# A change to a kernel

A Trainium2 kernel in Tile for eight cores. Each change is traced through the code before it is run; then its result is given, and at the end why.

## The inputs

From the reference program:

~~~python
D_MODEL = 2048
BATCH = 1
SEQ = 512
DEPTH = 1
DIFF_HEADS = 4
DIFF_QK_DIM = 64
DIFF_V_DIM = 2 * DIFF_QK_DIM
DIFF_WIDTH = DIFF_HEADS * DIFF_V_DIM
DIFF_QK_COLS = DIFF_HEADS * 2 * DIFF_QK_DIM
SWA_Q_HEADS = 8
SWA_KV_HEADS = 2
SWA_GROUP = SWA_Q_HEADS // SWA_KV_HEADS
SWA_HEAD_DIM = 64
SWA_WINDOW = 128
SWA_WIDTH = SWA_Q_HEADS * SWA_HEAD_DIM
SWA_KV_COLS = SWA_KV_HEADS * SWA_HEAD_DIM
RWKV_HEADS = 16
RWKV_HEAD_DIM = 64
RWKV_WIDTH = RWKV_HEADS * RWKV_HEAD_DIM
DECAY_LORA = 96
ICLR_LORA = 96
GATE_LORA = 256
RWKV_COLS = 3 * RWKV_WIDTH + DECAY_LORA + ICLR_LORA + GATE_LORA
MIX_WIDTH = DIFF_WIDTH + SWA_WIDTH + RWKV_WIDTH
IN_COLS = 2 * DIFF_QK_COLS + DIFF_WIDTH + SWA_WIDTH + 2 * SWA_KV_COLS + RWKV_COLS
FFN_HIDDEN = (8 * D_MODEL + 3 * 256 - 1) // (3 * 256) * 256
ALIBI_HEADS = DIFF_HEADS + SWA_Q_HEADS
Q_BLOCK = 128
NORM_EPS = 1e-5
RWKV_GN_EPS = 64e-5
NEG_INF = -1e30
kernel_name = 'hybrid_diffattn_swa_sink_rwkv7_swiglu'
~~~

The reference program's inputs, by name, type and shape, before any split over the cores:

~~~text
x: bfloat16 [1, 512, 2048]
attn_norm_g: bfloat16 [1, 2048]
w_in: bfloat16 [1, 2048, 5824]
diff_lambda: bfloat16 [1, 4, 64]
diff_subln_g: bfloat16 [1, 128]
swa_sinks: bfloat16 [1, 8]
rwkv_mu: bfloat16 [1, 3520]
rwkv_w0: bfloat16 [1, 1024]
rwkv_w2: bfloat16 [1, 96, 1024]
rwkv_a0: bfloat16 [1, 1024]
rwkv_a2: bfloat16 [1, 96, 1024]
rwkv_g2: bfloat16 [1, 256, 1024]
rwkv_k_k: bfloat16 [1, 1024]
rwkv_k_a: bfloat16 [1, 1024]
rwkv_r_k: bfloat16 [1, 16, 64]
rwkv_ln_w: bfloat16 [1, 1024]
rwkv_ln_b: bfloat16 [1, 1024]
w_out: bfloat16 [1, 2048, 2048]
ffn_norm_g: bfloat16 [1, 2048]
w_gate_up: bfloat16 [1, 2048, 11264]
w_down: bfloat16 [1, 5632, 2048]
final_norm_g: bfloat16 [2048]
~~~

## The kernel

This version passes the check below. Parts that the changes do not touch are left out, as marked.

~~~python
import collections
import contextlib
import functools
import ml_dtypes
import numpy as np
import concourse.bass as bass
from concourse import mybir
BF = mybir.dt.bfloat16
F32 = mybir.dt.float32
ALU = mybir.AluOpType
ACT = mybir.ActivationFunctionType
AX = mybir.AxisListType
GROUP = [list(range(8))]
C0 = float(np.exp(-0.5))
RW0 = 2304
SYNC = mybir.DependencyInfo(mybir.DependencyClass.Sync, mybir.DependencyReason.DATA)
def input_shard_spec():
# ... lines 18 to 27 left out
    for n in ("w2", "a2", "g2"):
        spec["rwkv_" + n] = (None, None, eight)
    return spec
def _constants():
    i = np.arange(128)
    j = np.arange(64)
# ... lines 34 to 36 left out
    ident = np.eye(128)
    parts = [
# ... lines 39 to 46 left out
        np.ones((128, 128)),
    ]
    pack = np.concatenate(parts, axis=1).astype(ml_dtypes.bfloat16)
    sel = np.zeros((128, 8, 128))
    for q in range(8):
        for p in range(16):
            sel[p::16, q, p * 8 + q] = 1.0
    sel = sel.reshape(128, 1024).astype(ml_dtypes.bfloat16)
    samep = ((i[:, None] // 8) == (i[None, :] // 8)).astype(np.float32)
    idx = np.arange(1, 13)
    m = 2.0 ** (-8.0 * idx / 12)
    di = np.arange(2, 12, 3)
    si = np.setdiff1d(np.arange(12), di)
    bias = np.zeros((8, 128, 2, 1024), np.float32)
    keys = np.concatenate([np.arange(256), np.arange(512)])[None, :]
    slot = (np.arange(768) >= 256)[None, :]
# ... lines 63 to 69 stand in the diff
                np.where((d2 >= 0) & (d2 < 128), -m[si[r]] * d2, -1e30),
            ],
            axis=1,
        ).astype(np.float32)
        hi = full.astype(ml_dtypes.bfloat16).astype(np.float32)
        bias[r, :, 0] = hi
        bias[r, :, 1] = np.where(full < -1e29, 0.0, full - hi)
    bias = bias.reshape(1024, 2048).astype(ml_dtypes.bfloat16)
    return pack, sel, samep, bias
def kernel(tc, ins, outs):
    nc = tc.nc
    pid = nc.partition_id()
    pack, selc, fpack, biasc = _constants()
    cpk = nc.inline_tensor(pack, name="cpk")
    csl = nc.inline_tensor(selc, name="csl")
    cfp = nc.inline_tensor(fpack, name="cfp")
    cbi = nc.inline_tensor(biasc, name="cbi")
    st = contextlib.ExitStack()
    v, s, g, te = nc.vector, nc.scalar, nc.gpsimd, nc.tensor
    x = ins["x"]
    w_in = ins["w_in"]
    W0 = st.enter_context(tc.sbuf_pool(name="W0", bufs=1, side="left"))
    PS = st.enter_context(tc.psum_pool(name="PS", bufs=1))
    NB = {"u": 3, "f": 2, "t": 1, "l": 2}
    def bank(dt=F32, shape=(128, 512), tag="u"):
        return PS.tile(list(shape), dt, name="bank" + tag, tag="bank" + tag, bufs=NB[tag])
    flip = [0]
    def evac(out, in_):
        flip[0] ^= 1
        if flip[0]:
            v.tensor_copy(out, in_)
        else:
            s.copy(out, in_)
    def after(dma, trig):
        tc.add_manual_dep(dma.ins, trig.ins.name, SYNC, reason="turn on the DMA engines")
# ... lines 105 to 108 left out
    same64 = cb[:, 128:256]
    id64 = cb[:, 256:320]
    up2 = cb[:, 320:448]
# ... lines 112 to 118 left out
    def flat(name, off=0, n=128):
        return ins[name][:].flatten()[bass.ds(off, n)].rearrange("(p a) -> p a", a=1)
    v.memset(pcm[:], 0.0)
    nc.scalar.dma_start(out=pcm[0:56, 3:4], in_=flat("rwkv_mu", pid * 56 + 3072, 56))
    for n in (1, 0, 2):
        nc.scalar.dma_start(out=pcm[:, n : n + 1], in_=flat("rwkv_mu", pid * 128 + 1024 * n))
    nc.scalar.dma_start(out=cb[:, 128:768], in_=cpk[:, 128:768])
    xts = []
    for tb in range(4):
        nc.sync.dma_start(out=wd[:, tb, :], in_=x[0, tb * 128 : (tb + 1) * 128, :])
        xts.append(wd[:, tb, :])
    stP1 = contextlib.ExitStack()
    P1 = stP1.enter_context(tc.sbuf_pool(name="P1", bufs=1, side="right"))
    stP2 = contextlib.ExitStack()
    heads = (slice(0, 64), slice(64, 128))
    mixd = w0t("mixd", [128, 8, 2, 128])
    mixs = w0t("mixs", [128, 4, 512])
    w_o = w0t("w_o", [128, 16, 256])
    xs = w0t("xs", [128, 4, 256])
    bias = w0t("bias", [128, 2, 1024])
    rsb = w0t("rsb", [128, 512], F32)
# ... lines 140 to 143 left out
    dc = w0t("dc", [128, 32], F32)
    pc = w0t("pc", [128, 32], F32)
    pcb = w0t("pcb", [128, 14])
    pcl = w0t("pcl", [128, 6])
    pcf = w0t("pcf", [128, 6], F32)
    mixr = w0t("mixr", [128, 8, 512], tag="wide")
    P2 = stP2.enter_context(tc.sbuf_pool(name="P2", bufs=1, side="left"))
    xT = [P1.tile([128, 4, 512], BF, name="xT%d" % i) for i in range(4)]
    def wtile(off, n):
        return w_in[0, :, bass.ds(off, n)].rearrange("(c p) n -> p c n", p=128)
    def wt(name):
        return P1.tile([128, 16, 128], BF, name=name)
    wsqk_t, wva_t, wdk_t, wdq_t = wt("wsqk_t"), wt("wva_t"), wt("wdk_t"), wt("wdq_t")
    wv_t, wr_t, wk_t, wl_t = wt("wv_t"), wt("wr_t"), wt("wk_t"), wt("wl_t")
    hd = pid // 2
    half = pid % 2
    kvh = pid // 4
    pc_late = [(4, "r_k"), (5, "ln_w"), (6, "ln_b")]
    for n, nm in ((2, "k_k"), (0, "w0"), (1, "a0"), (3, "k_a")):
        g.dma_start(out=pcb[:, 5 + n : 6 + n], in_=flat("rwkv_" + nm))
    v.memset(wl_t[:, :, 56:64], 0.0)
# ... lines 165 to 171 stand in the diff
    v.memset(dc[:, 19:20], -0.5)
    v.memset(dc[:, 20:28], -0.5)
    mhalf = dc[:, 19:20]
    mhalf8 = dc[:, 20:28]
    v.memset(onesf[:], 1.0)
    scanm = P2.tile([128, 512], BF, name="scanm")
    v.memset(scanm[:], 1.0)
    v.memset(scanm[:].rearrange("p (c t) -> p c t", t=64)[:, :, 0:1], 0.0)
    v.tensor_copy(identf, ident)
    pcA = w0t("pcA", [128, 16], F32)
    pst = bank(BF, (128, 1024))
    te.transpose(pst[:, 0:16], prowA[:], ident[0:16, 0:16])
    v.tensor_copy(pcA[:], pst[:, 0:16])
    def spread(out, col, n, m):
        ps = bank(tag="l")
        w = 128 // m
        for c in range(n):
            for j in range(m):
                te.matmul(ps[j * w : j * w + w, c * 128 : c * 128 + 128],
                          lhsT=col(c, j).to_broadcast([128, w]), rhs=identf, start=True, stop=True)
        if out is not None:
            v.tensor_copy(out, ps[:])
        return ps
    ss4 = w0t("ss4", [128, 4], F32)
    for tb in range(4):
        junk = P2.tile([128, 2048], BF, name="junk", tag="pT")
        for c4 in range(4):
            pt = bank(BF, (128, 4, 128), tag="u" if c4 % 2 else "f")
# ... lines 200 to 216 stand in the diff
    with tc.issue_after(powi.ins):
        for n, nm in pc_late:
            g.dma_start(out=pcl[:, 2 + n - 4 : 3 + n - 4], in_=flat("rwkv_" + nm))
        g.dma_start(out=pcl[:, 5:6], in_=flat("diff_subln_g"))
        for m in range(2):
            g.dma_start(out=pcl[:, m : m + 1], in_=flat("ffn_norm_g", m * 128))
    with tc.issue_after(lastmul.ins):
        v.tensor_copy(pc[:, 2:5], pcm[:, 0:3])
        v.tensor_copy(pc[:, 13:14], pcm[:, 3:4])
        v.tensor_scalar(dc[:, 0:3], pc[:, 2:5], -1.0, 1.0, op0=ALU.mult, op1=ALU.add)
        v.tensor_scalar(dc[:, 3:4], pc[:, 13:14], -1.0, 1.0, op0=ALU.mult, op1=ALU.add)
    ffn_g = [pcf[:, m : m + 1] for m in range(2)]
    mu = [pc[:, 2 + i : 3 + i] for i in range(3)] + [pc[:, 13:14]]
    kk_c, ka_c = pc[:, 7:8], pc[:, 8:9]
    rk_c, lnw_c, lnb_c, g08 = [pcf[:, 2 + i : 3 + i] for i in range(4)]
    om = [dc[:, i : i + 1] for i in range(4)]
    w0h, a0h = dc[:, 4:5], dc[:, 5:6]
    c2, c1 = dc[:, 6:7], dc[:, 7:8]
    queue = collections.deque()
    def fill(us):
        while queue and us > 0:
            cost, fn = queue.popleft()
            fn()
            us -= cost
    def proj_parts(w, done, parts=4, cost=1.05):
        state = {}
        def part(i):
            if i == 0:
                state["ps"] = bank(tag="f")
            n = 16 // parts
            for c in range(i * n, i * n + n):
                te.matmul(state["ps"][:], lhsT=w[:, c, :], rhs=xT[c // 4][:, c % 4, :], start=(c == 0), stop=(c == 15))
            if i == parts - 1:
                done(state["ps"])
        return [(cost, functools.partial(part, i)) for i in range(parts)]
    def run(parts):
        for _, fn in parts:
            fn()
    tms = [P2.tile([128, 513], F32, name="tm%d" % i) for i in range(2)]
# ... lines 256 to 287 stand in the diff
        trig = cc.last_trigger
        cc.wait_inc(cc.sems[0], inc, acquire=[lall])
    lora_dst = {}
    for nm, n in (("w2", 2), ("a2", 3), ("g2", 5)):
        lora_dst[nm] = P2.tile([56, n, 128], BF, name=nm + "p")
        g.memset(lora_dst[nm][:], 0.0)
    def lora_rows(nm, slot0, first, count):
        done = 0
        while done < count:
            j = first + done
            slot, p = j // 56, j % 56
            n = min(56 - p, count - done)
            nc.sync.dma_start(
                out=lora_dst[nm][p : p + n, slot - slot0, :], in_=ins["rwkv_" + nm][0, done : done + n, :]
            )
# ... lines 303 to 335 stand in the diff
        ps = bank()
# ... lines 337 to 410 stand in the diff
        stt = P2.tile([128, 8], F32, name="stt", bufs=8)
        if sink is None:
            v.tensor_reduce(stt[:, 1:2], ps[:, 0:w], axis=AX.X, op=ALU.max, negate=True)
        else:
            v.tensor_reduce(stt[:, 0:1], ps[:, 0:w], axis=AX.X, op=ALU.max)
# ... lines 416 to 442 stand in the diff
    def values():
        pt = bank(BF, (128, 8, 128), tag="t")
# ... lines 445 to 451 stand in the diff
    oss = P2.tile([128, 4], F32, name="oss")
    od = P2.tile([128, 2, 128], BF, name="od")
    def d_out(qb):
        r0, r1 = got["d", qb, 0][1], got["d", qb, 1][1]
        po = bank(tag="f")
        for c in range(2):
            for kb in range(NK[qb]):
                te.matmul(po[:, c * 128 : c * 128 + 128], lhsT=pT[:, kb, qb * 2 + c, :], rhs=vvd[:, kb, :],
                          start=(kb == 0), stop=(kb == NK[qb] - 1))
        v.tensor_mul(r1[:, 6:7], r1[:, 5:6], nlam)
# ... lines 462 to 473 stand in the diff
        s.activation(od[:], pt[:], ACT.Copy, scale=g08)
        with tc.collective(replica_groups=GROUP, shared_outs=[mixd[:]], sems=1, stream="attention") as cc:
            inc = cc.remote_dma_broadcast_einops(
                mixd[:].rearrange("p r a b -> p r (a b)"), od[:].rearrange("p a b -> p (a b)"), remote_sem=cc.sems[0],
                repeat="R p f -> S p R f",
            )
            cc.wait_inc(cc.sems[0], inc, acquire=[mixd[:]])
    qTs = P2.tile([64, 512], BF, name="qTs")
    kTs = P2.tile([64, 512], BF, name="kTs")
    def s_qk(ps):
        v.scalar_tensor_tensor(qTs[:], ps[0:64, :], 0.125, rsb[0:64, :], op0=ALU.mult, op1=ALU.mult)
        v.tensor_mul(kTs[:], ps[64:128, :], rsb[64:128, :])
    pTs = P2.tile([128, 2, 512], BF, name="pTs")
    osw = P2.tile([64, 512], BF, name="osw")
# ... lines 488 to 498 stand in the diff
            qs = slice(qb * 128, qb * 128 + 128)
            kbs = [0] if qb == 0 else [qb - 1, qb]
            for i, kb in enumerate(kbs):
                te.matmul(po[0:64, qs], lhsT=vvs[:, kb, :], rhs=pTs[:, i, qs], start=(i == 0), stop=(i == len(kbs) - 1))
        s.copy(osw[:], po[0:64, :])
        with tc.collective(replica_groups=GROUP, shared_outs=[mixs[:]], sems=1, stream="window") as cc:
            inc = cc.remote_dma_broadcast_einops(
# ... lines 506 to 545 stand in the diff
    def grid(fn, tag="u"):
        ps = bank(F32, (128, 8, 64), tag)
        for h in heads:
            for c in range(8):
                fn(ps, h, c)
        return ps
    def pair(l, r):
        return grid(
            lambda ps, h, c: te.matmul(
# ... lines 555 to 565 stand in the diff
    def tokens(src, dst):
        pt = bank(BF, (128, 8, 64))
# ... lines 568 to 574 stand in the diff
            ps = bank(F32, (128, 4, 128))
            for h in heads:
# ... lines 577 to 631 stand in the diff
    pN = grid(
        lambda ps, h, c: build(ps, h, c, [(Bn[h, c, :], GW[h, c, 64:128]), (Kn[h, c, :], Vn[h, c, :])]), tag="l"
    )
    MT = unit("MT")
    psM = grid(lambda ps, h, c: te.matmul(ps[h, c, :], lhsT=GW[h, c, 0:64], rhs=Bn[h, c, :], start=True, stop=True))
    v.tensor_add(MT[:], psM[:], bc8(id64))
    psH = grid(lambda ps, h, c: te.matmul(ps[h, c, :], lhsT=GW[h, c, 0:64], rhs=MB[h, c, :], start=True, stop=True))
    HT = unit("HT")
    v.tensor_add(HT[:], psH[:], c64(ar[:, 1, :]))
# ... lines 641 to 675 stand in the diff
            )
    def finish_mix(c0, n):
        pt = bank(BF, (128, 4, 64))
        for i in range(n):
            for h in heads:
                te.transpose(pt[h, i, :], yn[h, c0 + i, :], ident[h, h])
        t = slice(c0 * 64, (c0 + n) * 64)
        v.scalar_tensor_tensor(
            bon[:, t], pt[:, 0:n, :].rearrange("p a b -> p (a b)"), lnw_c, bon[:, t], op0=ALU.mult, op1=ALU.add
        )
        v.tensor_mul(ymix[:, t], bon[:, t], gT[:, t])
    S = None
    for c in range(8):
        if c < 7 and c:
            for h in heads:
                te.matmul(pN[h, c, :], lhsT=MT[h, c, :], rhs=S[h, :], start=False, stop=True, skip_group_check=True)
        if c:
            for h in heads:
                te.matmul(psY[h, c, :], lhsT=HT[h, c, :], rhs=S[h, :], start=False, stop=True, skip_group_check=True)
        if c < 7:
            S = P2.tile([128, 64], BF, name="S%d" % c)
            s.activation(S[:], pN[:, c, :], ACT.Copy, scale=Ep[:, c, 64:65])
# ... lines 698 to 708 stand in the diff
        cc.wait_inc(cc.sems[0], inc, acquire=[mixr[:]])
    fill(1000)
    stP1.close()
    stM.close()
    wo = ins["w_out"]
    after(nc.sync.dma_start(out=w_o[:, 0:4, :], in_=wo[0, 0:512, :].rearrange("(c p) n -> p c n", p=128)), trig)
    for R in range(8):
        after(
            nc.sync.dma_start(
                out=w_o[R * 16 : (R + 1) * 16, 4:8, :],
                in_=wo[0, 512 + R * 64 : 512 + (R + 1) * 64, :].rearrange("(k p) n -> p k n", p=16),
            ),
            trig,
        )
    after(nc.sync.dma_start(out=w_o[:, 8:16, :], in_=wo[0, 1024:2048, :].rearrange("(c p) n -> p c n", p=128)), trig)
    after(
        nc.sync.dma_start(out=xs[:], in_=x[0, :, bass.ds(pid * 256, 256)].rearrange("(t p) n -> p t n", p=128)), trig
    )
    g.memset(wd[64:128, 5, :], 0.0)
    after(nc.sync.dma_start(out=wd[:, 0:5, :], in_=ins["w_down"][0, 0:640, :].rearrange("(c p) n -> p c n", p=128)), trig)
    after(nc.sync.dma_start(out=wd[0:64, 5, :], in_=ins["w_down"][0, 640:704, :]), trig)
    W3 = st.enter_context(tc.sbuf_pool(name="W3", bufs=1, side="right", reuse_waits="tile"))
    wgu = ins["w_gate_up"]
    after(nc.sync.dma_start(out=samep, in_=cfp[:, :]), trig)
    wg4 = [W3.tile([128, 4, 1408], BF, name="wg%d" % i) for i in range(4)]
    for i in (3, 2, 1, 0):
        src = wgu[0, i * 512 : (i + 1) * 512, :].rearrange("(c p) n -> p c n", p=128)
# ... lines 736 to 742 stand in the diff
        mc = slice(m * 128, m * 128 + 128)
        for tb in range(4):
# ... lines 745 to 756 stand in the diff
    P3 = st.enter_context(tc.sbuf_pool(name="P3", bufs=1, side="left", reuse_waits="tile"))
    x2s = [P3.tile([128, 512], BF, name="x2s%d" % m) for m in range(2)]
    hxs = [P3.tile([128, 512], BF, name="hxs%d" % m) for m in range(2)]
    hx = [P3.tile([128, 8, 512], BF, name="hx%d" % m) for m in range(2)]
    sqs = [P3.tile([128, 512], BF, name="sqs%d" % m) for m in range(2)]
    ssm = P3.tile([1, 512], F32, name="ssm")
    ssa = P3.tile([8, 512], F32, name="ssa")
    for m in range(2):
        mc = slice(m * 128, m * 128 + 128)
        for c in range(8, 16):
            te.matmul(pso[m][:], lhsT=w_o[:, c, mc], rhs=srcs[c], start=False, stop=(c == 15), skip_group_check=True)
        s.activation(hxs[m][:], pso[m][:], ACT.Copy, scale=ffn_g[m])
        v.tensor_copy(x2s[m][:], pso[m][:])
        s.activation(sqs[m][:], pso[m][:], ACT.Square)
    pq = bank()
    for m in range(2):
        te.matmul(pq[0:1, :], lhsT=ones[:, 0:1], rhs=sqs[m][:], start=(m == 0), stop=(m == 1))
    v.tensor_copy(ssm[:], pq[0:1, :])
    with tc.collective(replica_groups=GROUP, shared_outs=[hx[0][:], hx[1][:], ssa[:]], sems=3) as cc:
        incs = []
        for m in range(2):
            incs.append(
                cc.remote_dma_broadcast_einops(hx[m][:], hxs[m][:], remote_sem=cc.sems[m], repeat="R p f -> S p R f")
            )
        incs.append(cc.remote_dma_broadcast_einops(ssa[:], ssm[:], remote_sem=cc.sems[2], repeat="R p f -> S (R p) f"))
# ... lines 782 to 784 left out
        trig = cc.last_trigger
    x2n = P3.tile([128, 4, 2, 128], BF, name="x2n")
    for m in range(2):
        pt = bank(BF, (128, 4, 128))
        for tb in range(4):
            te.transpose(pt[:, tb, :], x2s[m][:, tb * 128 : tb * 128 + 128], ident)
        evac(x2n[:, :, m, :], pt[:])
    rst = P3.tile([128, 512], F32, name="rst")
    rsx = P3.tile([128, 8], F32, name="rsx")
    def ffn_rstd():
        pr = bank(tag="t")
        for c in range(4):
            te.matmul(pr[:, c : c + 1], lhsT=ssa[:, c * 128 : c * 128 + 128], rhs=onesf[:], start=True, stop=True)
        v.tensor_scalar(rsx[:, 0:4], pr[:, 0:4], 1.0 / 2048, 1e-5, op0=ALU.mult, op1=ALU.add)
        g.tensor_tensor(rsx[:, 4:8], rsx[:, 0:4], mhalf8[:, 0:4], op=ALU.pow)
        spread(rst[:], lambda c, j: rsx[:, 4 + c : 5 + c], 4, 1)
    sel = P3.tile([128, 1024], BF, name="sel")
    after(nc.sync.dma_start(out=sel[:], in_=csl[:, :]), trig)
# ... lines 803 to 819 left out
    order = [(m, R) for m in range(2) for R in range(8)]
    rot = [0]
    def gate(off):
        ps = bank(tag="uuuffl"[rot[0] % 6])
# ... lines 824 to 838 left out
    ps = gate(640)
# ... lines 840 to 844 left out
    def down(tb):
# ... lines 846 to 853 left out
        inc = cc.remote_dma_broadcast_einops(
            rcv[tb][:], D[tb][:], remote_sem=cc.sems[tb], rearrange="R (S p) f -> S (R p) f"
        )
        cc.wait_inc(cc.sems[tb], inc, acquire=[rcv[tb][:]])
    def finish(tb):
        ps = bank(tag="f")
# ... lines 860 to 865 left out
        pt = bank(tag="f")
# ... lines 867 to 871 left out
        inc = cc.remote_dma_broadcast_einops(fin[tb][:], fo[:], remote_sem=cc.sems[4 + tb], repeat="R p f -> S p R f")
        cc.wait_inc(cc.sems[4 + tb], inc, acquire=[fin[tb][:]])
# ... lines 874 to 887 left out
~~~

## The check

Each version is built for the chip and then run in the instruction-level simulator with its race detector on. The run must end, and the outputs must be finite and agree with the reference within bounds. A version can fail by a data race, a semaphore race, a deadlock, NaN or inf, wrong values, a read of memory that it has not written, or a refusal by the build. The simulator fills memory that was never written with NaN and refuses most reads of bytes that still belong to an earlier tile. Tile gives a tile its slot at its first write; tiles of one tag take their slots in the order in which the code first writes them, while other ready work may be reordered; a deadlock over slots is found when the kernel is built. The race detector takes semaphore waits and drains, with what follows from them, as order. Queue order serves between TensorE's matmuls and transposes, except in the row-tile case below; on another engine it does not order a compute instruction's write after an earlier compute instruction's read, whatever the distance. It also counts as data races, when nothing orders them, two engines on one PSUM bank and 32-partition quadrant, reads included; two matmuls from different row tiles of one tiling mode into one bank and quadrant; and two Pool instructions in which different Q7 cores both read or both write the same 16 partitions, the cores being counted from each operand's start partition. A wait on an engine's compute instruction covers its earlier compute instructions. Most reads of SBUF or PSUM bytes last written under another tensor's name are refused, padding included.

## Change 1, to the kernel above

~~~diff
--- before.py
+++ after.py
@@ -63,7 +63,7 @@
     d2 = i[:, None] + 128.0 - np.arange(256)[None, :]
     for r in range(8):
         h = r % 2
-        d1 = i[:, None] + np.where(slot, 384 - 128 * h, 128 * h) - keys
+        d1 = i[:, None] + 128 * h + 256 * slot - keys
         full = np.concatenate(
             [
                 np.where(d1 >= 0, -m[di[r // 2]] * d1, -1e30),
@@ -165,7 +165,6 @@
     nc.sync.dma_start(out=wl_t[:, :, 0:56], in_=wtile(RW0 + 3072 + pid * 56, 56))
     nc.sync.dma_start(out=wl_t[:, :, 64:128], in_=wtile(2176 + kvh * 64, 64))
     nc.sync.dma_start(out=wk_t[:], in_=wtile(RW0 + 1024 + pid * 128, 128))
-    nc.sync.dma_start(out=wv_t[:], in_=wtile(RW0 + 2048 + pid * 128, 128))
     nc.sync.dma_start(out=wr_t[:], in_=wtile(RW0 + pid * 128, 128))
     snk = w0t("snk", [128, 1])
     lam4 = w0t("lam4", [128, 256])
@@ -200,17 +199,10 @@
             for ci in range(4):
                 c = c4 * 4 + ci
                 te.transpose(pt[:, ci, :], xts[tb][:, c * 128 : (c + 1) * 128], ident)
-            if c4 == 3 and tb % 2 == 0:
-                for ci in range(4):
-                    s.activation(
-                        xT[c4][:, ci, tb * 128 : (tb + 1) * 128], pt[:, ci, :], ACT.Copy,
-                        scale=pcA[:, c4 * 4 + ci : c4 * 4 + ci + 1],
-                    )
-            else:
-                v.tensor_mul(
-                    xT[c4][:, :, tb * 128 : (tb + 1) * 128], pt[:],
-                    pcA[:, c4 * 4 : c4 * 4 + 4].unsqueeze(2).to_broadcast([128, 4, 128]),
-                )
+            v.tensor_mul(
+                xT[c4][:, :, tb * 128 : (tb + 1) * 128], pt[:],
+                pcA[:, c4 * 4 : c4 * 4 + 4].unsqueeze(2).to_broadcast([128, 4, 128]),
+            )
         s.activation(junk[:], xts[tb], ACT.Square, accum_out=ss4[:, tb : tb + 1])
     lastmul = v.tensor_scalar(ss4[:], ss4[:], 1.0 / 2048, 1e-5, op0=ALU.mult, op1=ALU.add)
     powi = g.tensor_tensor(rs4[:], ss4[:], mhalf8[:, 0:4], op=ALU.pow)
@@ -256,32 +248,36 @@
     for t in tms:
         g.memset(t[:, 0:1], 0.0)
     turn = [0]
-    def shift(ps, m, i, out):
+    def shift1(ps, m, i):
         tm = tms[turn[0] % 2]
         turn[0] += 1
         v.tensor_mul(tm[0:m, 1:513], ps[0:m, :], rsb[0:m, :])
         o = P2.tile([128, 512], F32, name="tmo", bufs=2)
         s.activation(o[0:m, :], tm[0:m, 1:513], ACT.Copy, scale=om[i][0:m, :])
+        return tm, o, m, i
+    def shift2(parts, out):
+        tm, o, m, i = parts
         return v.scalar_tensor_tensor(out[0:m, :], tm[0:m, 0:512], mu[i][0:m, :], o[0:m, :], op0=ALU.mult, op1=ALU.add)
     def t512(name, dt=BF, tag=None):
         return P2.tile([128, 512], dt, name=name, tag=tag or name)
+    EN = mybir.EngineType
     stM = contextlib.ExitStack()
-    stM.enter_context(tc.manual_schedule(engines={mybir.EngineType.PE}))
+    stM.enter_context(tc.manual_schedule(engines={EN.PE, EN.DVE, EN.Activation}))
     got = {}
-    run(proj_parts(wl_t, lambda ps: got.update(l=ps)))
-    kT = t512("kT")
-    kparts = proj_parts(wk_t, lambda ps: shift(ps, 128, 1, kT))
-    run(kparts[:1])
+    def keep(name):
+        return lambda ps: got.__setitem__(name, ps)
+    lparts = proj_parts(wl_t, keep("l"))
+    run(lparts[:3])
     spread(rsb[:], lambda c, j: rs4[:, c : c + 1], 4, 1)
+    run(lparts[3:])
     lmine = P2.tile([56, 512], BF, name="lmine")
-    lmi = shift(got["l"], 56, 3, lmine)
-    with tc.issue_after(lmi.ins):
-        v.tensor_copy(pc[:, 5:9], pcb[:, 5:9])
-        v.tensor_scalar(dc[:, 4:6], pc[:, 5:7], 0.5, None, op0=ALU.mult)
-        v.tensor_scalar(dc[:, 6:7], pc[:, 8:9], 0.5, None, op0=ALU.mult)
-        v.tensor_scalar(dc[:, 7:8], pc[:, 8:9], -0.5, 1.0, op0=ALU.mult, op1=ALU.add)
+    shift2(shift1(got["l"], 56, 3), lmine)
     vbT = t512("vbT")
     v.tensor_mul(vbT[64:128, :], got["l"][64:128, :], rsb[64:128, :])
+    v.tensor_copy(pc[:, 5:9], pcb[:, 5:9])
+    v.tensor_scalar(dc[:, 4:6], pc[:, 5:7], 0.5, None, op0=ALU.mult)
+    v.tensor_scalar(dc[:, 6:7], pc[:, 8:9], 0.5, None, op0=ALU.mult)
+    v.tensor_scalar(dc[:, 7:8], pc[:, 8:9], -0.5, 1.0, op0=ALU.mult, op1=ALU.add)
     lall = w0t("lall", [128, 8, 512], tag="wide")[0:56]
     with tc.collective(replica_groups=GROUP, shared_outs=[lall], sems=1) as cc:
         inc = cc.remote_dma_broadcast_einops(lall, lmine[:], remote_sem=cc.sems[0], repeat="R p f -> S p R f")
@@ -303,33 +299,26 @@
             done += n
     lora_rows("w2", 0, 0, 96)
     lora_rows("a2", 1, 96, 96)
+    after(nc.sync.dma_start(out=wv_t[:], in_=wtile(RW0 + 2048 + pid * 128, 128)), trig)
     after(nc.sync.dma_start(out=wdk_t[:], in_=wtile(512 + hd * 128, 128)), trig)
     after(nc.sync.dma_start(out=wdq_t[:], in_=wtile(hd * 128, 128)), trig)
-    nc.sync.dma_start(out=bias[:], in_=cbi[bass.ds(pid * 128, 128), :].rearrange("p (a b) -> p a b", a=2))
-    for o, off, n in (
-        (wva_t[:], 1024 + hd * 128, 128),
-        (wsqk_t[:, :, 0:64], 1536 + pid * 64, 64),
-        (wsqk_t[:, :, 64:128], 2048 + kvh * 64, 64),
-    ):
-        nc.sync.dma_start(out=o, in_=wtile(off, n))
+    nc.sync.dma_start(out=wva_t[:], in_=wtile(1024 + hd * 128, 128))
     lora_rows("g2", 3, 192, 256)
-    w2p, a2p, g2p = lora_dst["w2"], lora_dst["a2"], lora_dst["g2"]
     nc.sync.dma_start(out=snk[:], in_=ins["swa_sinks"][:, :].to_broadcast([128, 1]))
     nc.sync.dma_start(
         out=lam4[:], in_=ins["diff_lambda"][:].flatten().rearrange("(a b) -> a b", a=1).to_broadcast([128, 256])
     )
-    run(kparts[1:])
+    nc.sync.dma_start(out=wsqk_t[:, :, 0:64], in_=wtile(1536 + pid * 64, 64))
+    nc.sync.dma_start(out=wsqk_t[:, :, 64:128], in_=wtile(2048 + kvh * 64, 64))
+    nc.sync.dma_start(out=bias[:], in_=cbi[bass.ds(pid * 128, 128), :].rearrange("p (a b) -> p a b", a=2))
+    w2p, a2p, g2p = lora_dst["w2"], lora_dst["a2"], lora_dst["g2"]
+    run(proj_parts(wk_t, keep("k")))
+    kT = t512("kT")
+    shift2(shift1(got["k"], 128, 1), kT)
     ksq = t512("ksq")
     s.activation(ksq[:], kT[:], ACT.Square, scale=kk_c)
-    vT = t512("vT")
-    run(proj_parts(wv_t, lambda ps: shift(ps, 128, 2, vT)))
-    pss = bank()
-    for c in range(4):
-        te.matmul(pss[:, c * 2 : c * 2 + 2], lhsT=ksq[:, c * 128 : c * 128 + 128],
-                  rhs=same64.rearrange("p (h n) -> p h n", h=2)[:, :, 0], start=True, stop=True)
-    kss = P2.tile([128, 16], F32, name="kss")
-    v.tensor_scalar(kss[:, 0:8], pss[:, 0:8], 1e-24, None, op0=ALU.max)
-    g.tensor_tensor(kss[:, 8:16], kss[:, 0:8], mhalf8, op=ALU.pow)
+    rparts = proj_parts(wr_t, keep("r"))
+    run(rparts[:2])
     tw = P2.tile([56, 2, 512], BF, name="tw")
     s.activation(tw[:], lall[:, 0:2, :], ACT.Tanh)
     def lora(wp, src, n, s0):
@@ -337,74 +326,66 @@
         for i in range(n):
             te.matmul(ps[:], lhsT=wp[:, i, :], rhs=src[:, s0 + i, :], start=(i == 0), stop=(i == n - 1))
         return ps
-    rT = t512("rT")
-    rparts = proj_parts(wr_t, lambda ps: shift(ps, 128, 0, rT))
-    run(rparts[:1])
+    pss = bank()
+    for c in range(4):
+        te.matmul(pss[:, c * 2 : c * 2 + 2], lhsT=ksq[:, c * 128 : c * 128 + 128],
+                  rhs=same64.rearrange("p (h n) -> p h n", h=2)[:, :, 0], start=True, stop=True)
+    psw = lora(w2p, tw, 2, 0)
     psa = lora(a2p, lall, 3, 1)
-    psw = lora(w2p, tw, 2, 0)
+    kss = P2.tile([128, 16], F32, name="kss")
+    v.tensor_scalar(kss[:, 0:8], pss[:, 0:8], 1e-24, None, op0=ALU.max)
+    g.tensor_tensor(kss[:, 8:16], kss[:, 0:8], mhalf8, op=ALU.pow)
     thw = t512("thw")
     s.activation(thw[:], psw[:], ACT.Tanh, bias=w0h, scale=0.5)
     tha = t512("tha")
     s.activation(tha[:], psa[:], ACT.Tanh, bias=a0h, scale=0.5)
-    rn = spread(None, lambda c, j: kss[:, 8 + 2 * c + j : 9 + 2 * c + j], 4, 2)
-    kkn = t512("kkn")
-    v.scalar_tensor_tensor(kkn[:], kT[:], kk_c, rn[:], op0=ALU.mult, op1=ALU.mult)
-    run(rparts[1:])
+    ah = t512("ah")
+    s.activation(ah[:], tha[:], ACT.Copy, scale=0.5, bias=0.5)
     sig = t512("sig", F32)
     v.tensor_scalar(sig[:], thw[:], 0.5, 0.5, op0=ALU.mult, op1=ALU.add)
     cs = t512("cs", F32)
     v.tensor_tensor_scan(cs[:], scanm[:], sig[:], 0.0, op0=ALU.mult, op1=ALU.add)
+    run(rparts[2:3])
+    rn = spread(None, lambda c, j: kss[:, 8 + 2 * c + j : 9 + 2 * c + j], 4, 2)
+    run(rparts[3:])
     Ep = P2.tile([128, 8, 65], F32, name="Ep")
     g.memset(Ep[:, :, 0:1], 1.0)
     E3 = t512("E3", F32)
     c64 = lambda ap: ap.rearrange("p (c t) -> p c t", t=64)
     s.activation(Ep[:, :, 1:65], c64(cs[:]), ACT.Exp, scale=-C0)
-    expi = s.activation(E3[:], cs[:], ACT.Exp, scale=C0)
-    ah = t512("ah")
-    s.activation(ah[:], tha[:], ACT.Copy, scale=0.5, bias=0.5)
+    s.activation(E3[:], cs[:], ACT.Exp, scale=C0)
+    kkn = t512("kkn")
+    v.scalar_tensor_tensor(kkn[:], kT[:], kk_c, rn[:], op0=ALU.mult, op1=ALU.mult)
     b2 = t512("b2")
     g.tensor_mul(b2[:], ah[:], kkn[:])
+    ar = P2.tile([128, 2, 512], BF, name="ar")
+    v.scalar_tensor_tensor(c64(ar[:, 0, :]), c64(kkn[:]), -1.0, Ep[:, :, 0:64], op0=ALU.mult, op1=ALU.mult)
+    bh, kh = t512("bh"), t512("kh")
     km = t512("km")
     s.activation(km[:], tha[:], ACT.Identity, scale=c2, bias=c1)
     g.tensor_mul(km[:], km[:], kT[:])
-    ar = P2.tile([128, 2, 512], BF, name="ar")
-    v.scalar_tensor_tensor(c64(ar[:, 0, :]), c64(kkn[:]), -1.0, Ep[:, :, 0:64], op0=ALU.mult, op1=ALU.mult)
-    bh, kh = t512("bh"), t512("kh")
+    rsh = shift1(got["r"], 128, 0)
     v.tensor_mul(bh[:], b2[:], E3[:])
-    v.tensor_mul(c64(ar[:, 1, :]), c64(rT[:]), Ep[:, :, 1:65])
-    khi = v.tensor_mul(kh[:], km[:], E3[:])
-    with tc.issue_after(khi.ins):
-        v.tensor_copy(pcf[:, 0:5], pcl[:, 0:5])
-        v.tensor_scalar(pcf[:, 5:6], pcl[:, 5:6], 0.8, None, op0=ALU.mult)
-        v.tensor_copy(dc[:, 9:10], snk[:])
-        lprod = P2.tile([128, 2, 64], F32, name="lprod")
-        l4 = lam4[:].rearrange("p (a b n) -> p a b n", a=2, b=2)
-        v.tensor_mul(lprod[:], l4[:, :, 0, :], l4[:, :, 1, :])
-        v.tensor_reduce(dc[:, 10:12], lprod[:], axis=AX.X, op=ALU.add)
-    with tc.issue_after(expi.ins):
-        s.activation(dc[:, 12:14], dc[:, 10:12], ACT.Exp)
-    v.tensor_sub(dc[:, 14:15], dc[:, 13:14], dc[:, 12:13])
-    v.tensor_scalar(dc[:, 15:16], dc[:, 14:15], -0.2, None, op0=ALU.add)
-    snkf, nlam = dc[:, 9:10], dc[:, 15:16]
+    vparts = proj_parts(wv_t, keep("v"))
+    run(vparts[:2])
     kTd = t512("kTd")
     qT = P2.tile([128, 2, 128], BF, name="qT")
-    qoff = (half * 128, 384 - half * 128)
+    mine2 = lambda ap: ap.rearrange("p (j h t) -> p j h t", j=2, h=2)[:, :, bass.ds(half, 1), :]
+    def q_done(ps):
+        v.scalar_tensor_tensor(
+            qT[:].unsqueeze(2), ps[:, 0:256].rearrange("p (j h t) -> p j h t", j=2, h=1), 0.125, mine2(rsb[:]),
+            op0=ALU.mult, op1=ALU.mult,
+        )
     def q_part(i):
         if i == 0:
             got["q"] = bank(tag="f")
         for c in range(i * 8, i * 8 + 8):
-            for j in range(2):
-                te.matmul(got["q"][:, j * 128 : j * 128 + 128], lhsT=wdq_t[:, c, :],
-                          rhs=xT[c // 4][:, c % 4, bass.ds(qoff[j], 128)], start=(c == 0 and j == 0), stop=(c == 15),
-                          skip_group_check=True)
+            te.matmul(got["q"][:, 0:256].rearrange("p (j h t) -> p j h t", j=2, h=1), lhsT=wdq_t[:, c, :],
+                      rhs=mine2(xT[c // 4][:, c % 4, :]), start=(c == 0), stop=(c == 15))
         if i == 1:
-            for j in range(2):
-                v.scalar_tensor_tensor(
-                    qT[:, j, :], got["q"][:, j * 128 : j * 128 + 128], 0.125, rsb[:, bass.ds(qoff[j], 128)],
-                    op0=ALU.mult, op1=ALU.mult,
-                )
-    def scores(lhs, rhs, w, b0, sink, tag):
-        ps = bank(tag=tag)
+            q_done(got["q"])
+    def scores(lhs, rhs, w, b0, sink):
+        ps = bank(tag="f")
         te.matmul(ps[:, 0:w], lhsT=lhs, rhs=rhs, start=True, stop=False)
         for i in range(2):
             te.matmul(ps[:, 0:w], lhsT=ident, rhs=bias[:, i, b0 : b0 + w], start=False, stop=(i == 1))
@@ -416,27 +397,31 @@
             v.tensor_scalar(stt[:, 1:2], stt[:, 0:1], sink, -1.0, op0=ALU.max, op1=ALU.mult)
         pe = P2.tile([128, 512], BF, name="pe", bufs=4)
         s.activation(pe[:, 0:w], ps[:, 0:w], ACT.Exp, bias=stt[:, 1:2], accum_out=stt[:, 2:3])
+        if sink is not None:
+            s.activation(stt[:, 3:4], sink, ACT.Exp, bias=stt[:, 1:2])
+        return pe, stt, w, sink
+    def settle(entry):
+        pe, stt, w, sink = entry
         den = stt[:, 2:3]
         if sink is not None:
-            s.activation(stt[:, 3:4], sink, ACT.Exp, bias=stt[:, 1:2])
             v.tensor_add(stt[:, 4:5], stt[:, 2:3], stt[:, 3:4])
             den = stt[:, 4:5]
         v.reciprocal(stt[:, 5:6], den)
         if sink is not None:
             v.tensor_scalar(pe[:, 0:w], pe[:, 0:w], stt[:, 5:6], None, op0=ALU.mult)
-        return pe, stt
-    def turned(pe, nk, dst):
+    def turned(pe, nk, dst, eng):
         pt = bank(BF, (128, 8, 128), tag="t")
         for i in range(nk):
             te.transpose(pt[:, i, :], pe[:, i * 128 : i * 128 + 128], ident)
-        evac(dst, pt[:, 0:nk, :])
+        eng(dst, pt[:, 0:nk, :])
     pT = P2.tile([128, 4, 4, 128], BF, name="pT")
     NK = (2, 4)
     def d_scores(qb, c):
         w = NK[qb] * 128
-        got["d", qb, c] = scores(qT[heads[c], qb, :], kTd[heads[c], 0:w], w, 256 * qb, None, "f")
+        got["d", qb, c] = scores(qT[heads[c], qb, :], kTd[heads[c], 0:w], w, 256 * qb, None)
     def d_turn(qb, c):
-        turned(got["d", qb, c][0], NK[qb], pT[:, 0 : NK[qb], qb * 2 + c, :])
+        settle(got["d", qb, c])
+        turned(got["d", qb, c][0], NK[qb], pT[:, 0 : NK[qb], qb * 2 + c, :], v.tensor_copy)
     vaT = t512("vaT")
     vvd = P2.tile([128, 4, 128], BF, name="vvd")
     vvs = P2.tile([128, 4, 64], BF, name="vvs")
@@ -445,7 +430,7 @@
         for tb in range(4):
             te.transpose(pt[:, tb, :], vaT[:, tb * 128 : tb * 128 + 128], ident)
             te.transpose(pt[:, 4 + tb, 0:64], vbT[64:128, tb * 128 : tb * 128 + 128], ident[64:128, 64:128])
-        s.copy(vvd[:], pt[:, 0:4, :])
+        v.tensor_copy(vvd[:], pt[:, 0:4, :])
         s.copy(vvs[:], pt[:, 4:8, 0:64])
     odn = P2.tile([128, 2, 128], F32, name="odn")
     ods = P2.tile([128, 2, 128], BF, name="ods")
@@ -462,12 +447,12 @@
         v.tensor_scalar(odn[:, qb, :], po[:, 0:128], r0[:, 5:6], None, op0=ALU.mult)
         v.scalar_tensor_tensor(odn[:, qb, :], po[:, 128:256], r1[:, 6:7], odn[:, qb, :], op0=ALU.mult, op1=ALU.add)
         s.activation(ods[:, qb, :], odn[:, qb, :], ACT.Square, accum_out=oss[:, qb : qb + 1])
-        if qb:
-            v.tensor_scalar(oss[:, 0:2], oss[:, 0:2], 1.0 / 128, 1e-5, op0=ALU.mult, op1=ALU.add)
-            g.tensor_tensor(oss[:, 2:4], oss[:, 0:2], mhalf8[:, 0:2], op=ALU.pow)
-            for j in range(2):
-                v.tensor_scalar(ods[:, j, :], odn[:, j, :], oss[:, 2 + j : 3 + j], None, op0=ALU.mult)
+    def d_norm():
+        v.tensor_scalar(oss[:, 0:2], oss[:, 0:2], 1.0 / 128, 1e-5, op0=ALU.mult, op1=ALU.add)
+        g.tensor_tensor(oss[:, 2:4], oss[:, 0:2], mhalf8[:, 0:2], op=ALU.pow)
     def d_send():
+        for j in range(2):
+            v.tensor_scalar(ods[:, j, :], odn[:, j, :], oss[:, 2 + j : 3 + j], None, op0=ALU.mult)
         pt = bank(BF, (128, 2, 128), tag="t")
         for qb in range(2):
             te.transpose(pt[:, qb, :], ods[:, qb, :], ident)
@@ -488,11 +473,12 @@
     def s_scores(qb):
         k0, nk, j0 = (0, 1, 128) if qb == 0 else (qb - 1, 2, 0)
         got["s", qb] = scores(
-            qTs[:, qb * 128 : qb * 128 + 128], kTs[:, k0 * 128 : (k0 + nk) * 128], nk * 128, 768 + j0, snkf, "f"
+            qTs[:, qb * 128 : qb * 128 + 128], kTs[:, k0 * 128 : (k0 + nk) * 128], nk * 128, 768 + j0, snkf
         )
     def s_turn(qb):
         nk = 1 if qb == 0 else 2
-        turned(got["s", qb][0], nk, pTs[:, 0:nk, qb * 128 : qb * 128 + 128])
+        settle(got["s", qb])
+        turned(got["s", qb][0], nk, pTs[:, 0:nk, qb * 128 : qb * 128 + 128], v.tensor_copy)
     def s_out():
         po = bank(tag="f")
         for qb in range(4):
@@ -506,40 +492,6 @@
                 mixs[:], osw[:], remote_sem=cc.sems[0], repeat="R (k p) f -> S (R p) k f", sizes={"k": 4}
             )
             cc.wait_inc(cc.sems[0], inc, acquire=[mixs[:]])
-    def add(cost, fn, *args):
-        queue.append((cost, functools.partial(fn, *args)))
-    queue.extend(proj_parts(wdk_t, lambda ps: v.tensor_mul(kTd[:], ps[:], rsb[:])))
-    for i in range(2):
-        add(1.05, q_part, i)
-    va_parts = proj_parts(wva_t, lambda ps: v.tensor_mul(vaT[:], ps[:], rsb[:]))
-    order = [(1, 0), (1, 1), (0, 0), (0, 1)]
-    queue.append(va_parts[0])
-    for i in range(2):
-        add(0.8, d_scores, *order[i])
-    queue.extend(va_parts[1:3])
-    for i in range(2):
-        add(0.4, d_turn, *order[i])
-    queue.append(va_parts[3])
-    for i in range(2, 4):
-        add(0.5, d_scores, *order[i])
-    sq_parts = proj_parts(wsqk_t, s_qk)
-    queue.extend(sq_parts[0:2])
-    add(0.6, values)
-    for i in range(2, 4):
-        add(0.3, d_turn, *order[i])
-    queue.extend(sq_parts[2:4])
-    add(0.5, d_out, 0)
-    add(0.8, d_out, 1)
-    add(0.5, s_scores, 0)
-    add(0.5, s_scores, 1)
-    add(0.4, s_turn, 0)
-    add(0.3, d_send)
-    add(0.5, s_scores, 2)
-    add(0.4, s_turn, 1)
-    add(0.5, s_scores, 3)
-    add(0.4, s_turn, 2)
-    add(0.4, s_turn, 3)
-    add(0.6, s_out)
     bc8 = lambda ap: ap.unsqueeze(1).to_broadcast([128, 8, 64])
     def unit(name, n=64, tag=None):
         return P2.tile([128, 8, n], BF, name=name, tag=tag or name, bufs=8 if tag else 1)
@@ -555,11 +507,11 @@
                 ps[h, c, :], lhsT=l[h, c * 64 : c * 64 + 64], rhs=r[h, c * 64 : c * 64 + 64], start=True, stop=True
             )
         )
-    def step(name, l, r, add_=None):
+    def step(name, l, r, add_=None, eng=None):
         out = unit(name, tag="ut")
         ps = grid(lambda ps, h, c: te.matmul(ps[h, c, :], lhsT=l[h, c, :], rhs=r[h, c, :], start=True, stop=True))
         if add_ is None:
-            s.copy(out[:], ps[:])
+            (eng or s.copy)(out[:], ps[:])
         else:
             v.tensor_add(out[:], ps[:], add_[:])
         return out
@@ -568,7 +520,7 @@
         for h in heads:
             for c in range(8):
                 te.transpose(pt[h, c, :], src[h, c * 64 : c * 64 + 64], ident[h, h])
-        evac(dst, pt[:])
+        s.copy(dst, pt[:])
     def apply(name, l, r, add_):
         out = unit(name, 128)
         for c0 in (0, 4):
@@ -577,55 +529,73 @@
                 for c in range(4):
                     te.matmul(ps[h, c, :], lhsT=l[h, c0 + c, :], rhs=r[h, c0 + c, :], start=True, stop=True)
             if add_ is None:
-                evac(out[:, c0 : c0 + 4, :], ps[:])
+                (s.copy if c0 else v.tensor_copy)(out[:, c0 : c0 + 4, :], ps[:])
             else:
                 v.tensor_add(out[:, c0 : c0 + 4, :], ps[:], add_[:, c0 : c0 + 4, :])
         return out
-    FILL = 1.1
+    kd = proj_parts(wdk_t, lambda ps: v.tensor_mul(kTd[:], ps[:], rsb[:]))
+    va = proj_parts(wva_t, lambda ps: v.tensor_mul(vaT[:], ps[:], rsb[:]))
+    sq = proj_parts(wsqk_t, s_qk, 8, 0.52)
     RHS = unit("RHS", 128)
     Vn, Bn, Kn = unit("Vn"), unit("Bn"), unit("Kn")
     Ad, Nn, Ld, IL = unit("Ad", tag="ut"), unit("Nn"), unit("Ld", tag="ut"), unit("IL", tag="ut")
-    tokens(vT[:], Vn[:])
+    MB, MK, MA = unit("MB"), unit("MK"), unit("MA")
     psL = pair(bh[:], ar[:, 0, :])
     v.tensor_mul(Ld[:], psL[:], bc8(up16))
     psA = pair(ar[:, 0, :], bh[:])
     v.tensor_mul(Ad[:], psA[:], bc8(lo16))
     v.tensor_add(IL[:], Ld[:], bc8(id64))
     v.tensor_mul(Nn[:], psA[:], bc8(lon))
-    fill(1.5 * FILL)
+    rT = t512("rT")
+    shift2(rsh, rT)
+    run(vparts[2:])
     A2 = step("A2", Ld, Ad)
     L2 = step("L2", Ad, Ld)
-    MB, MK, MA = unit("MB"), unit("MK"), unit("MA")
-    fill(FILL)
+    v.tensor_mul(kh[:], km[:], E3[:])
+    vsh = shift1(got["v"], 128, 2)
+    vT = t512("vT")
+    run(kd[:1])
     A4 = step("A4", L2, A2)
     Q1 = step("Q1", A2, IL, IL)
     L4 = step("L4", A2, L2)
-    psm = pair(bh[:], ar[:, 1, :])
-    v.tensor_mul(MB[:], psm[:], bc8(up2[:, 64:128]))
-    fill(FILL)
+    v.tensor_mul(c64(ar[:, 1, :]), c64(rT[:]), Ep[:, :, 1:65])
+    shift2(vsh, vT)
+    run(kd[1:2])
+    psMA = pair(kh[:], ar[:, 0, :])
     A8 = step("A8", L4, A4)
     Q2 = step("Q2", A4, Q1, Q1)
-    psm = pair(kh[:], ar[:, 0, :])
-    v.tensor_mul(MA[:], psm[:], bc8(up2[:, 0:64]))
-    fill(FILL)
+    v.tensor_mul(MA[:], psMA[:], bc8(up2[:, 0:64]))
+    tokens(vT[:], Vn[:])
+    run(kd[2:3])
     DT = step("DT", A8, Q2, Q2)
     tokens(ar[:, 0, :], RHS[:, :, 0:64])
     psx = grid(lambda ps, h, c: te.matmul(ps[h, c, :], lhsT=MA[h, c, :], rhs=Vn[h, c, :], start=True, stop=True))
-    evac(RHS[:, :, 64:128], psx[:])
-    fill(FILL)
+    s.copy(RHS[:, :, 64:128], psx[:])
+    run(kd[3:])
     BT = step("BT", Nn, DT)
+    R1 = apply("R1", DT, RHS, None)
     Bm = step("Bm", DT, Nn)
-    R1 = apply("R1", DT, RHS, None)
+    q_part(0)
+    q_part(1)
+    R2 = apply("R2", BT, R1, R1)
+    B2T = step("B2T", Bm, BT)
     tokens(bh[:], Bn[:])
-    fill(FILL)
-    B2T = step("B2T", Bm, BT)
-    R2 = apply("R2", BT, R1, R1)
+    psMB = pair(bh[:], ar[:, 1, :])
+    v.tensor_mul(MB[:], psMB[:], bc8(up2[:, 64:128]))
+    run(va[:1])
+    GW = apply("GW", B2T, R2, R2)
     tokens(kh[:], Kn[:])
-    psm = pair(kh[:], ar[:, 1, :])
-    v.tensor_mul(MK[:], psm[:], bc8(up2[:, 64:128]))
-    fill(FILL)
-    GW = apply("GW", B2T, R2, R2)
-    fill(FILL)
+    psMK = pair(kh[:], ar[:, 1, :])
+    v.tensor_mul(MK[:], psMK[:], bc8(up2[:, 64:128]))
+    run(va[1:2])
+    sg = P2.tile([56, 5, 512], BF, name="sg")
+    gsum = P2.tile([128, 1], F32, name="gsum")
+    gT = t512("gT")
+    rk = t512("rk")
+    rksel = P2.tile([128, 128], BF, name="rksel")
+    bon = t512("bon")
+    s.activation(sg[:], lall[:, 3:8, :], ACT.Tanh, scale=0.5)
+    g.tensor_mul(rk[:], rT[:], km[:])
     def build(ps, h, c, pairs):
         for i, (l, r) in enumerate(pairs):
             te.matmul(ps[h, c, :], lhsT=l, rhs=r, start=(c == 0 and i == 0), stop=False, skip_group_check=True)
@@ -641,35 +611,71 @@
     psY = grid(
         lambda ps, h, c: build(ps, h, c, [(MB[h, c, :], GW[h, c, 64:128]), (MK[h, c, :], Vn[h, c, :])]), tag="l"
     )
-    sg = P2.tile([56, 5, 512], BF, name="sg")
-    with tc.issue_after(expi.ins):
-        s.activation(sg[:], lall[:, 3:8, :], ACT.Tanh, scale=0.5)
-    gsum = P2.tile([128, 1], F32, name="gsum")
-    gT = t512("gT")
-    rk = t512("rk")
-    g.tensor_mul(rk[:], rT[:], km[:])
-    rksel = P2.tile([128, 128], BF, name="rksel")
+    v.tensor_copy(pcf[:, 0:5], pcl[:, 0:5])
+    v.tensor_scalar(pcf[:, 5:6], pcl[:, 5:6], 0.8, None, op0=ALU.mult)
+    v.tensor_copy(dc[:, 9:10], snk[:])
+    lprod = P2.tile([128, 2, 64], F32, name="lprod")
+    l4 = lam4[:].rearrange("p (a b n) -> p a b n", a=2, b=2)
+    v.tensor_mul(lprod[:], l4[:, :, 0, :], l4[:, :, 1, :])
+    v.tensor_reduce(dc[:, 10:12], lprod[:], axis=AX.X, op=ALU.add)
     v.tensor_scalar(rksel[:], same64, rk_c, None, op0=ALU.mult)
-    bon = t512("bon")
-    def gate_bonus():
+    snkf, nlam = dc[:, 9:10], dc[:, 15:16]
+    def lam():
+        s.activation(dc[:, 12:14], dc[:, 10:12], ACT.Exp)
+        v.tensor_sub(dc[:, 14:15], dc[:, 13:14], dc[:, 12:13])
+        v.tensor_scalar(dc[:, 15:16], dc[:, 14:15], -0.2, None, op0=ALU.add)
+    def gate_out():
         psg = bank()
         for i in range(5):
             te.matmul(psg[:, 0:1], lhsT=g2p[:, i, :], rhs=ones[0:56, 0:1], start=(i == 0), stop=(i == 4))
         v.tensor_scalar(gsum[:], psg[:, 0:1], 0.5, None, op0=ALU.mult)
         s.activation(gT[:], lora(g2p, sg, 5, 0)[:], ACT.Identity, scale=0.5, bias=gsum[:])
+        lam()
+    def bonus():
         psb = bank()
         te.matmul(psb[:], lhsT=rksel[:], rhs=rk[:], start=True, stop=True)
         v.tensor_mul(bon[:], psb[:], vT[:])
         v.tensor_scalar(bon[:], bon[:], lnb_c, None, op0=ALU.add)
-    queue.insert(2, (1.8, gate_bonus))
+    def add(cost, fn, *args):
+        queue.append((cost, functools.partial(fn, *args)))
+    queue.extend(va[2:])
+    add(0.8, d_scores, 1, 0)
+    add(1.4, gate_out)
+    add(0.8, d_scores, 1, 1)
+    queue.extend(sq[0:2])
+    add(0.4, d_turn, 1, 0)
+    queue.extend(sq[2:4])
+    add(0.4, d_turn, 1, 1)
+    add(0.5, d_scores, 0, 0)
+    add(0.3, bonus)
+    add(0.5, d_scores, 0, 1)
+    queue.extend(sq[4:6])
+    add(0.3, d_turn, 0, 0)
+    queue.extend(sq[6:8])
+    add(0.3, d_turn, 0, 1)
+    add(0.6, values)
+    add(0.5, s_scores, 0)
+    add(0.5, s_scores, 1)
+    add(0.5, d_out, 0)
+    add(0.7, d_out, 1)
+    add(0.4, s_turn, 0)
+    add(0.0, d_norm)
+    add(0.5, s_scores, 2)
+    add(0.4, s_turn, 1)
+    add(0.5, s_scores, 3)
+    add(0.3, d_send)
+    add(0.4, s_turn, 2)
+    add(0.4, s_turn, 3)
+    add(0.6, s_out)
     ymix = t512("ymix")
     yn = unit("yn")
     bst = P2.tile([128, 8, 6], F32, name="bst")
     bag = P2.tile([128, 8, 2], F32, name="bag")
     brs = P2.tile([128, 8], F32, name="brs")
-    def norm(c0, n):
+    def norm1(c0, n):
         v.tensor_scalar(brs[:, c0 : c0 + n], bag[:, c0 : c0 + n, 1], 64e-5, None, op0=ALU.add)
         g.tensor_tensor(brs[:, c0 : c0 + n], brs[:, c0 : c0 + n], mhalf8[:, 0:n], op=ALU.pow)
+    def norm2(c0, n):
         for c in range(c0, c0 + n):
             v.tensor_scalar(
                 yn[:, c, :], psY[:, c, :], bag[:, c, 0:1], brs[:, c : c + 1], op0=ALU.subtract, op1=ALU.mult
@@ -698,11 +704,17 @@
         v.bn_stats(bst[:, c, :], psY[:, c, :])
         v.bn_aggr(bag[:, c, :], bst[:, c, :])
         if c == 3:
-            norm(0, 4)
-        fill(0.55)
-    finish_mix(0, 4)
-    norm(4, 4)
-    fill(1.5)
+            norm1(0, 4)
+        if c == 4:
+            norm2(0, 4)
+        if c == 6:
+            finish_mix(0, 4)
+        if c < 7:
+            fill(0.8)
+    norm1(4, 4)
+    fill(0.5)
+    norm2(4, 4)
+    fill(0.8)
     finish_mix(4, 4)
     with tc.collective(replica_groups=GROUP, shared_outs=[mixr[:]], sems=1) as cc:
         inc = cc.remote_dma_broadcast_einops(mixr[:], ymix[:], remote_sem=cc.sems[0], repeat="R p f -> S p R f")
@@ -736,7 +748,7 @@
         nc.sync.dma_start(out=wg4[i][:, :, 0:704], in_=src[:, :, bass.ds(pid * 704, 704)])
         nc.sync.dma_start(out=wg4[i][:, :, 704:768], in_=src[:, :, bass.ds(5632 + 640 + pid * 704, 64)])
         nc.sync.dma_start(out=wg4[i][:, :, 768:1408], in_=src[:, :, bass.ds(5632 + pid * 704, 640)])
-    md = mixd[:].rearrange("p (h a) b t -> p h a b t", a=2)
+    md = mixd[:].rearrange("p (h a) b t -> p h b a t", a=2)
     srcs = [None] * 4 + [mixs[:, i, :] for i in range(4)] + [mixr[:, i, :] for i in range(8)]
     pso = [bank(tag="l") for _ in range(2)]
     for m in range(2):
@@ -745,12 +757,8 @@
             te.matmul(pso[m][:, tb * 128 : tb * 128 + 128], lhsT=xs[:, tb, mc], rhs=ident, start=(tb == 0), stop=False,
                       skip_group_check=True)
         for c in range(4):
-            for o, r in (
-                (slice(0, 256), md[:, c, :, 0, :]),
-                (slice(256, 384), md[:, c, 1, 1, :]),
-                (slice(384, 512), md[:, c, 0, 1, :]),
-            ):
-                te.matmul(pso[m][:, o], lhsT=w_o[:, c, mc], rhs=r, start=False, stop=False, skip_group_check=True)
+            te.matmul(pso[m][:].rearrange("p (j a t) -> p j a t", j=2, a=2), lhsT=w_o[:, c, mc], rhs=md[:, c, :, :, :],
+                      start=False, stop=False, skip_group_check=True)
         for c in range(4, 8):
             te.matmul(pso[m][:], lhsT=w_o[:, c, mc], rhs=srcs[c], start=False, stop=False, skip_group_check=True)
     stP2.close()
~~~

### Trace

1. The diff, in order:
- `d1` becomes `128 * h + 256 * slot`.
- The `wv_t` load moves behind `trig`.
- The ACT branch of the xT evacuation goes.
- `shift` splits into `shift1` and `shift2`.
- `manual_schedule` now holds PE, DVE and Activation.
- Projections, LoRA and the elementwise chain are reordered (banks u, f, l; tags tmo, ut).
- q takes `mine2` views.
- `scores` loses `settle`, and `turned` gets `eng`.
- `d_norm` leaves `d_out`.
- The old queue goes; the grid phase uses direct `run(...)` calls.
- `gate_bonus` splits into `gate_out` and `bonus`, and a new queue is filled after psY.
- `norm` splits in two.
- The chunk loop gets `norm2` at c 4, `finish_mix` at c 6 and `fill(0.8)` for c < 7.
- `md` and the pso matmul views change.

2. Token layout. Do bias, q, rsb and md agree? Core r has h = r % 2. Query block j now sits at 128h + 256j. `mine2` views 512 columns as (j=2, h=2, t=128) and takes h = `half`, so j=0 starts at 128·half and j=1 at 256 + 128·half. `NK = (2, 4)` covers 256 and 512 keys, and the last query rows are at most 255 and 511. `md` is "p h b a t" and pso columns are (j a t): column block 2j + a takes core half a, block j. All four agree.

3. Shapes of those views. The q output is [128,2,1,128], as are its rhs and the scalar_tensor_tensor operands `qT[:].unsqueeze(2)` and `mine2(rsb[:])`. The pso pair is [128,2,2,128], 512 fp32 columns in one bank. q's first matmul has start at c == 0 over all 256 columns; pso's accumulate after the xs matmul with `start=(tb == 0)`, whose clearing covers the whole bank (the Trainium skill's PSUM page), and the four xs matmuls set the bits of all 512 columns. No shape fault appears.

4. Three engines now run in code order. Does a tag's slot wait on a reader later in that order? Tag f (2): l, k, r, v, kd, q, va, in turn. l's readers (`shift1`, `vbT`) precede r's first part. k's `shift1` precedes v's. r's `shift1` precedes `vparts[:2]`. v's `vsh` precedes `kd[:1]`. q is read inside `q_part(1)`, before va. No wait points forward.

5. Tag u (3): pss, psw and psa are held together, and psL comes after all their readers. psMA is live across A8 and Q2, three in all, with A8's bank copied out by `s.copy` at once. Tag l: rsb, rn, then pN and psY, rn's reader kkn coming earlier. Tag t (1): each user's readers stand in the same function.

6. Tag ut (8): Ld, Ad, IL, A2, L2, A4, Q1, L4, then A8 takes a slot after `L2 = step("L2", Ad, Ld)`, the last use of Ld and Ad. DT comes after IL's last use in Q1; BT after A2's in L4; Bm after L2's in L4. tmo (2): r's follows l's `shift2`; v's follows k's. pe (4): s0 comes after d_turn(1,0), s1 after (1,1), s2 after (0,0), s3 after (0,1) in queue order. Slots do not deadlock.

7. Values moved. `pcf` is copied before `rksel` reads rk_c; `dc[:, 9:10]` is written before any s_scores; `lam` runs in `gate_out`, ahead of `d_out` in the queue. `got["d", ...][1]` is still stt in the four-tuple. The `pc[:, 5:9]` copy precedes `ksq`. These close.

8. Question: are `bon` and `gT` written before `finish_mix(0, 4)` reads them? That function does `v.scalar_tensor_tensor(bon[:, t], pt..., lnw_c, bon[:, t], ...)` and then `v.tensor_mul(ymix[:, t], bon[:, t], gT[:, t])`. Their writers are `bonus` and `gate_out`, both only on the queue. The queue is filled just before the chunk loop, and no `fill` stands between. So the number of entries popped before c 6 decides.

9. The queue head with costs: va[2] 1.05, va[3] 1.05, d_scores(1,0) 0.8, gate_out 1.4, d_scores(1,1) 0.8, sq[0] 0.52, sq[1] 0.52, d_turn(1,0) 0.4, sq[2] 0.52, sq[3] 0.52, d_turn(1,1) 0.4, d_scores(0,0) 0.5, bonus 0.3. `bonus` is the thirteenth.

10. `fill` pops while `us > 0`. Running it with 0.8:
- c=0: va[2] leaves -0.25, stop.
- c=1: va[3], stop.
- c=2: d_scores(1,0) leaves 0.0, stop.
- c=3: norm1(0,4), then gate_out leaves -0.6, stop.
- c=4: norm2(0,4), then d_scores(1,1) leaves 0.0.
- c=5: sq[0] leaves 0.28, sq[1] leaves -0.24.

At c=6, `if c == 6: finish_mix(0, 4)` stands before that trip's `fill`. Seven entries have run: gT is written, `bonus` is not. Rounding cannot help, as 8.48 of cost precedes `bonus`.

11. What does that read find? `bon = t512("bon")` has no writer outside `finish_mix` other than `v.tensor_mul(bon[:], psb[:], vT[:])` and the line after it in `bonus`, issued in the last fills. Tile takes dependencies from traced order, so the finish_mix instruction has no earlier writer to wait for; it is itself bon's first write and takes the slot with in1 reading columns 0 to 255 unwritten. Those bytes are either never-written SBUF or another tile's. DVE being in manual order, nothing moves `bonus` in front; a dependency would point the other way, since `bonus` overwrites bon after this read.

12. Is the old order different? Before, `finish_mix(0, 4)` came after the loop, with `queue.insert(2, (1.8, gate_bonus))` near the head and many fills before. The new placement lost that.

13. Remaining places. norm2(0,4) at c 4 follows norm1 at c 3, and bag[0:4] is complete then. yn is written before finish_mix's transposes. `finish_mix(4, 4)` follows more fills but is met later. `d_norm` at cost 0.0 is popped while us is positive, ahead of `d_send`.

14. Weighing: layout, slots and moved scalars hold. The one fault is certain on every schedule: `finish_mix(0, 4)` in trip 6 reads `bon` before `bonus` has been traced. The simulator's refusal of a read of unwritten or foreign bytes should come before any NaN reaches an output. The forecast is a read of memory that was not written.

Verdict before the run: it reads memory that it has not written, or goes out of bounds (chance of passing: 3 in 100).

### Result

The version read memory that it had not written, or went out of bounds.

~~~text
concourse.bass_interp.WorkerFailure: Worker process crashed during simulation: 1 (exit code 1), 2 (exit code 1), 3 (exit code 1), 4 (exit code 1), 5 (exit code 1), 6 (exit code 1), 7 (exit code 1), 8 (exit code 1)
Worker 1 raised RuntimeError: Attempt to read data for sbuf tensor bon_1018 (id: 121) accessed memory that's uninitialized
(The other workers' errors are in this exception's `raised`, and on stderr.)
~~~

## Trying a fix

Step 11 found this fault. The message's `bon_1018` is the tile `bon`, which `finish_mix(0, 4)` reads in trip 6 while `bonus`, thirteenth in the queue, is not yet issued. A repair can pop `bonus` earlier; placing it directly behind `gate_out` keeps the early `finish_mix`.

~~~diff
--- before.py
+++ after.py
@@ -642,4 +642,5 @@
     add(0.8, d_scores, 1, 0)
     add(1.4, gate_out)
+    add(0.3, bonus)
     add(0.8, d_scores, 1, 1)
     queue.extend(sq[0:2])
@@ -648,5 +649,4 @@
     add(0.4, d_turn, 1, 1)
     add(0.5, d_scores, 0, 0)
-    add(0.3, bonus)
     add(0.5, d_scores, 0, 1)
     queue.extend(sq[4:6])
~~~

`bonus` becomes fifth: trip 3 ends with `gate_out`, trip 4 pops `bonus` and then `d_scores(1, 1)`, so both `bon` and `gT` are written two trips before `finish_mix(0, 4)`. Its operands `rk`, `rksel` and `vT` exist before the loop. Its tag u bank is read at once, so no slot is held, and the tag f order stays. The remaining risk is a later fault that the stop hid. Chance of passing: 87 in 100.

The patched version passed the check.

The run confirms that the patched order cures the fault; it was not run on a chip. The forecast's "both `bon` and `gT` are written two trips before" holds for `bon` only: `gate_out` is popped in trip 3, three trips before trip 6. The same move also serves `finish_mix(4, 4)`. Given up is only `bonus` as filler between `d_scores(0, 0)` and `d_scores(0, 1)`; the early `finish_mix(0, 4)` stays.

## Why change 1 failed

The rule comes from the code: a value has its writer only where the queue entry that writes it is popped before the reader is issued. Before the change, `gate_bonus` stood third in the queue and each trip's `fill(0.55)` popped at least one entry, so it was issued within three trips, while both `finish_mix` calls came after the loop. The change moved both sides: `finish_mix(0, 4)` went forward into trip 6, and `bonus` went back to thirteenth in the queue.

A chip would be harmed: the code reads bytes that do not hold the bonus and sends the result, so values would be wrong (not run).

The trace in hindsight. The forecast was right. Step 10 decided it, and its recount holds. Step 11's two possibilities, "never-written SBUF or another tile's", are settled by the message as the first. Step 13 leaves `finish_mix(4, 4)` as "met later"; the count says more. Trip 6 pops `d_turn(1, 0)` and `sq[2]`, `fill(0.5)` pops `sq[3]`, and `fill(0.8)` pops `d_turn(1, 1)` and `d_scores(0, 0)`, so `bonus` would still be waiting there (not run). The patched version keeps the layout and slot changes of steps 2 to 6, and its pass leaves no other doubt that bears on the fault.

To carry over. When a change moves a consumer, its producer in a cost-driven queue, or the costs and fills between them, pop the queue by hand, fill by fill, and check for every consumer, inside the loop or after it, that the producer leaves the queue before that consumer is issued.
